# A change to a kernel

A Trainium2 kernel in raw Bass. Each change is traced through the code before it is run; then its result is given, and at the end why.

## The inputs

From the reference program:

~~~python
D_MODEL = 1024
BATCH = 1
SEQ = 256
DEPTH = 2
DEC_BATCH = 1
DEC_SEQ = 32
PAST_LEN = 128
CHUNK = 64
Q_BLOCK = 128
HEAD_DIM = 64
ROPE_THETA = 10000.0
N_HEADS_A = 4
N_KV_A = 2
WINDOW_A = 128
N_HEADS_B = 4
N_IDX_HEADS = 4
IDX_DIM = 64
TOPK_MAX = 256
N_HEADS_C = 4
N_HEADS_D = 4
Q_LORA = 256
KV_LORA = 128
NOPE_DIM = 64
ROPE_DIM = 32
V_DIM_D = 64
D_MIX = (N_HEADS_A + N_HEADS_B + N_HEADS_C) * HEAD_DIM + N_HEADS_D * V_DIM_D
D_FF = 2816
DN_ALPHA = (2 * DEPTH) ** 0.25
DN_BETA = (8 * DEPTH) ** -0.25
LN_EPS = 1e-5
RMS_EPS = 1e-6
IN_SPLITS = (
    N_HEADS_A * HEAD_DIM, N_KV_A * HEAD_DIM, N_KV_A * HEAD_DIM,
    N_HEADS_B * HEAD_DIM, HEAD_DIM, HEAD_DIM,
    N_IDX_HEADS * IDX_DIM, IDX_DIM, N_IDX_HEADS,
    N_HEADS_C * HEAD_DIM, N_HEADS_C * HEAD_DIM, N_HEADS_C * HEAD_DIM,
    Q_LORA, KV_LORA, ROPE_DIM,
)
D_IN = sum(IN_SPLITS)
kernel_name = 'hybrid_streaming_encoder_step'
_drawn_inputs = setup_inputs
def setup_inputs(seed: int = 0) -> dict:
    key = jax.random.key(seed)
    ks = jax.random.split(key, 24)
    def nrm(k, shape, scale):
        return jax.random.normal(k, shape, jnp.float32) * scale
    win = min(WINDOW_A, PAST_LEN)
    return {
        'x_prompt': nrm(ks[0], (BATCH, SEQ, D_MODEL), 1.0),
        'x_sample': nrm(ks[1], (DEC_BATCH, DEC_SEQ, D_MODEL), 1.0),
        'cache_a_k': nrm(ks[2], (DEPTH, DEC_BATCH, win, N_KV_A, HEAD_DIM), 1.0),
        'cache_a_v': nrm(ks[3], (DEPTH, DEC_BATCH, win, N_KV_A, HEAD_DIM), 1.0),
        'cache_b_k': nrm(ks[4], (DEPTH, DEC_BATCH, PAST_LEN, HEAD_DIM), 1.0),
        'cache_b_v': nrm(ks[5], (DEPTH, DEC_BATCH, PAST_LEN, HEAD_DIM), 1.0),
        'cache_b_kidx': nrm(ks[6], (DEPTH, DEC_BATCH, PAST_LEN, IDX_DIM), 1.0),
        'cache_c_k': nrm(ks[7], (DEPTH, DEC_BATCH, PAST_LEN, N_HEADS_C, HEAD_DIM), 1.0),
        'cache_c_v': nrm(ks[8], (DEPTH, DEC_BATCH, PAST_LEN, N_HEADS_C, HEAD_DIM), 1.0),
        'cache_d_ckv': nrm(ks[9], (DEPTH, DEC_BATCH, PAST_LEN, KV_LORA), 1.0),
        'cache_d_krope': nrm(ks[10], (DEPTH, DEC_BATCH, PAST_LEN, ROPE_DIM), 1.0),
        'ln_g': 1.0 + nrm(ks[11], (DEPTH, 3, D_MODEL), 0.02),
        'ln_b': nrm(ks[12], (DEPTH, 3, D_MODEL), 0.02),
        'ffn_gate': nrm(ks[13], (DEPTH, 2, D_MODEL, D_FF), D_MODEL ** -0.5),
        'ffn_up': nrm(ks[14], (DEPTH, 2, D_MODEL, D_FF), D_MODEL ** -0.5),
        'ffn_down': nrm(ks[15], (DEPTH, 2, D_FF, D_MODEL), DN_BETA * D_FF ** -0.5),
        'w_in': nrm(ks[16], (DEPTH, D_MODEL, D_IN), D_MODEL ** -0.5),
        'attn_sinks': nrm(ks[17], (DEPTH, N_HEADS_A), 0.5),
        'g_cq': 1.0 + nrm(ks[18], (DEPTH, Q_LORA), 0.02),
        'g_ckv': 1.0 + nrm(ks[19], (DEPTH, KV_LORA), 0.02),
        'w_uq': nrm(ks[20], (DEPTH, Q_LORA, N_HEADS_D * (NOPE_DIM + ROPE_DIM)), Q_LORA ** -0.5),
        'w_ukv': nrm(ks[21], (DEPTH, KV_LORA, N_HEADS_D * (NOPE_DIM + V_DIM_D)), KV_LORA ** -0.5),
        'w_o': nrm(ks[22], (DEPTH, D_MIX, D_MODEL), DN_BETA * D_MIX ** -0.5),
    }
def setup_inputs(seed=0):
    import zlib
    import numpy as np
    out = dict(_drawn_inputs(seed))
    spreads = {}
    factors = {'cache_c_k': 4.801,
     'cache_d_krope': 3.36,
     'attn_sinks': 54.134,
     'g_cq': 8.0,
     'g_ckv': 2.867}
    for name, (base, spread) in spreads.items():
        noise = np.random.default_rng([zlib.crc32(name.encode()), seed]).standard_normal(out[name].shape)
        drawn = base * np.exp(spread * noise) if base else spread * noise
        out[name] = __import__('jax').numpy.asarray(drawn.astype(out[name].dtype))
    for name, factor in factors.items():
        out[name] = (out[name] * factor).astype(out[name].dtype)
    return out
~~~

## The kernel

This version passes the check below. Parts that the changes do not touch are left out, as marked.

~~~python
from contextlib import ExitStack
import concourse.bass as bass
from concourse import mybir
ALU = mybir.AluOpType
ACT = mybir.ActivationFunctionType
F32 = mybir.dt.float32
F32R = mybir.dt.float32r
BF16 = mybir.dt.bfloat16
AX_X = mybir.AxisListType.X
P = 128
DEPTH = 2
D_MODEL, D_FF = 1024, 2816
SEQ, DEC, PAST = 256, 32, 128
TOK = SEQ + DEC
KEYS = TOK + PAST
SKEYS = PAST + DEC
KD = D_MODEL // P
# ... lines 18 to 21 left out
V_TOK = 484
# ... lines 23 to 27 left out
CH = 2048
# ... lines 29 to 31 left out
FFN_CHUNKS = GU_CHUNKS + DOWN_CHUNKS
# ... lines 33 to 35 left out
FFN0_AT, MIX_AT = 0, FFN_CHUNKS
WO_AT = MIX_AT + MIX_CHUNKS
FFN1_AT = WO_AT + WO_CHUNKS
LAYER_CHUNKS = FFN1_AT + FFN_CHUNKS
TM_AT = MIX_AT + 2
# ... lines 41 to 50 stand in the diff
def fm_local(i):
    return MIX_AT + i + (TM_CHUNKS if i >= 2 else 0)
def fm_chunk(local):
    return local - MIX_AT - (TM_CHUNKS if local >= TM_AT else 0)
def chunk_width(local):
# ... lines 56 to 58 left out
    if TM_AT <= local < TM_AT + TM_CHUNKS:
        return 4 * V_TOK
    if MIX_AT <= local < WO_AT - 1:
        return 8 * P * len(FM_TILES[fm_chunk(local)])
# ... lines 63 to 66 left out
KI, KB, KA, CKV, KC, KR = 0, 1, 2, 3, 4, 6
FM_TILES = ((0, 1), (2, 3), (4, 5), (6, 7), (8, 9), (10, 11), (12,), (13,), (14,))
# ... lines 69 to 71 left out
ROPED = 5
# ... lines 73 to 76 left out
WO_ROW = {"A": 0, "B": 1, "C": 2, "D": 3}
SWAP_AT = (0, 4, 0, 6)
D_SWAP = 1
TM_BANK = (2, 3, 6)
PV_BANK = (0, 4, 2, 0)
WO_PARTS = (("C", "A"), ("B", "D"))
SLOT = {"A": lambda h: h, "C": lambda h: h, "B": lambda h: 2 * (h % 2) + h // 2, "D": lambda h: 2 * (h % 2) + h // 2}
def tile_bank(t):
    return (0, 1, 4, 5)[t] if t < 4 else 7 - t % 2
def encoder_program(nc, weights, x_in, ln_gb, rms_g, sinks, k_cache, v_cache, tables, mats, masks, kr_tables,
                    out_y, out_k, out_ka, out_v, out_vs, out_va):
    ctx = ExitStack()
    with ctx:
# ... lines 90 to 100 left out
        raw, _ = sb("raw", [P, NRAW, CH])
        w_high, _ = sb("w_high", [P, NSPLIT, CH], F32R)
        w_low, _ = sb("w_low", [P, NSPLIT, CH], F32R)
        hT, _ = sb("hT", [P, KD, TOK])
        x_high, _ = sb("x_high", [P, KD, TOK], F32R)
        x_low, _ = sb("x_low", [P, KD, TOK], F32R)
        z_at = at[0]
        z, _ = sb("z", [P, KD, TOK])
        rope_x, e = sb("rope_x", [P, 2, 2, TOK], offset=z_at)
        rope_a, e = sb("rope_a", [P, 2, TOK], offset=e)
        rope_b, e = sb("rope_b", [P, 2, TOK], offset=e)
        tab, _ = sb("tab", [P, 2, 2, TOK])
        mat, _ = sb("mat", [P, 7, P])
        kr_tab, _ = sb("kr_tab", [P, 2, 3, 16])
        msk, _ = sb("msk", [P, 1024], BF16)
        gb, _ = sb("gb", [P, DEPTH, 3, 2, KD])
        rg, _ = sb("rg", [P, DEPTH, 3])
        snk, _ = sb("snk", [P, DEPTH, 9])
        eps, _ = sb("eps", [P, 1])
        c_z, _ = sb("c_z", [P, 4, 448], offset=at[0])
        oc_high, e = sb("oc_high", [P, 2, TOK], F32R, offset=at[0])
        oc_low, _ = sb("oc_low", [P, 2, TOK], F32R, offset=e)
        zsq, _ = sb("zsq", [P, 2, TOK])
        zsum, _ = sb("zsum", [P, 2, TOK])
        zsqsum, _ = sb("zsqsum", [P, 2, TOK])
        rstd, _ = sb("rstd", [P, TOK])
        msq, _ = sb("msq", [P, TOK])
        var, _ = sb("var", [P, TOK])
        qs, _ = sb("qs", [P, 2, P])
# ... lines 130 to 132 left out
        silu_g, e = sb("silu_g", [P, 2, TOK], offset=e)
# ... lines 134 to 136 left out
        minus_mean, e = sb("minus_mean", [P, TOK], offset=e)
        shift, e = sb("shift", [P, 2, 2], offset=e)
        ends = [e]
        qT, e = sb("qT", [P, 8, TOK], offset=phase_at)
        kT, e = sb("kT", [P, 7, KEYS], offset=e)
# ... lines 142 to 150 left out
        v_tok, e = sb("v_tok", [P, 3, V_TOK], offset=e)
# ... lines 152 to 165 left out
        ps = ctx.enter_context(nc.psum_tensor("ps", [P, 8, 512], F32))
# ... lines 167 to 174 left out
        m_blk0, m_a1, m_c1 = msk[:, 0:128], msk[:, 128:384], msk[:, 384:640]
        m_strict, id_bf = msk[:, 640:896], msk[:, 896:1024]
        rep_bf, _ = sb("rep_bf", [32, P], BF16, offset=max(ends))
        def sem(name):
            return ctx.enter_context(nc.semaphore(name))
        const_landed = sem("const_landed")
# ... lines 181 to 187 left out
        low_ready = sem("low_ready")
        chunk_used = sem("chunk_used")
# ... lines 190 to 201 left out
        early_read, early_scaled = sem("early_read"), sem("early_scaled")
# ... lines 203 to 205 left out
        values_copied = sem("values_copied")
        v_parts_ready, v_parts_copied, v_added = sem("v_parts_ready"), sem("v_parts_copied"), sem("v_added")
        half_ready, proj_copied = sem("half_ready"), sem("proj_copied")
        swapped = sem("swapped")
        roped = sem("roped")
# ... lines 211 to 223 left out
        kr_roped, kr_projected, kr_copied, k_shared = sem("kr_roped"), sem("kr_projected"), sem("kr_copied"), sem("k_shared")
# ... lines 225 to 235 left out
        def gate_bank(t):
            return (0, 6, 4)[t % 3]
# ... lines 238 to 243 left out
        def next_chunks(n):
            return (n // 3 + (n % 3 == 2)) * LAYER_CHUNKS + (MIX_AT, FFN1_AT, FFN0_AT)[n % 3]
        def early_before(n):
            return EARLY.index(n)
# ... lines 248 to 265 left out
        def _(sp):
# ... lines 267 to 295 left out
        def _(pool):
            pool.wait_ge(raw_landed[1], 16)
            for dst, src in ((tab, tables), (mat, mats), (gb, ln_gb), (rg, rms_g), (snk, sinks), (kr_tab, kr_tables)):
                pool.dma_start(dst[:], src).then_inc(const_landed, 16)
            pool.dma_start(msk[:, 0:1024], masks[:, 0:1024]).then_inc(const_landed, 16)
            pool.dma_start(rep_bf[:, :], masks[0:32, 1024:1152]).then_inc(const_landed, 16)
            links = [0]
            def link(ins):
                links[0] += 1
                ins.then_inc(pool_link, 1)
                pool.wait_ge(pool_link, links[0])
            def square_sums(n):
                for q in (1, 2):
                    pool.wait_ge(zsq_ready, 5 * n + q + 1)
                    pool.tensor_tensor(zsqsum[:, :, :], zsqsum[:, :, :], zsq[:, :, :], ALU.add).then_inc(zsq_added, 1)
                    pool.wait_ge(zsq_added, squares_added(n, q))
                link(pool.tensor_tensor(zsqsum[:, 0, :], zsqsum[:, 0, :], zsqsum[:, 1, :], ALU.add))
                pool.wait_ge(zsq_ready, 5 * n + 4)
                pool.tensor_tensor(zsqsum[:, 0, :], zsqsum[:, 0, :], zsq[:, 0, :], ALU.add).then_inc(zsqsum_ready, 1)
            def low(l, local):
                c = l * LAYER_CHUNKS + local
                r, wh, wl = chunk(local)
                pool.wait_ge(low_ready, c)
                pool.wait_ge(high_ready, c + 1)
                for i in range(4):
                    n = slice(512 * i, 512 * i + 512)
                    ins = pool.tensor_tensor(wl[:, n], r[:, n], wh[:, n].bitcast(F32), ALU.subtract)
                ins.then_inc(low_ready, 1)
            for l in range(DEPTH):
                square_sums(3 * l)
# ... lines 326 to 334 stand in the diff
                pool.wait_ge(cache_landed, 32 * (l + 1))
                pool.dma_start(out_va[l], v_past[32:128, 0:128]).then_inc(stored, 16)
                pool.wait_ge(k_shared, 2 * (l + 1))
                pool.wait_ge(latent_ready, 2 * (l + 1))
                pool.wait_ge(proj_copied, TILES * l + T_CKV + 1)
                pool.wait_ge(kr_copied, l + 1)
                pool.dma_start(out_k[l, :, 0:KR, :], kT[:, 0:KR, 0:TOK]).then_inc(stored, 16)
# ... lines 342 to 344 left out
                pool.dma_start(out_k[l, 64:96, KR, :], kT[64:96, KR, 0:TOK]).then_inc(stored, 16)
                low(l, WO_AT + 3)
                low(l, WO_AT + 4)
                pool.dma_start(out_ka[l], kT[:, KA, TOK + 32:KEYS]).then_inc(stored, 16)
# ... lines 349 to 352 left out
        def _(pe):
            links = [0]
            def link(mm):
                links[0] += 1
                mm.then_inc(pe_link, 1)
                pe.wait_ge(pe_link, links[0])
# ... lines 359 to 362 left out
            def ffn(l, i):
                f, base = 2 * l + i, (FFN0_AT, FFN1_AT)[i]
                event = 3 * l + (0, 2)[i]
                def gate_up(t, k, m=0):
                    _, wh, wl = (a.rearrange("p (g k n) -> p g k n", g=2, k=KD) for a in chunk(base + t))
# ... lines 368 to 381 left out
                def first_two(k):
                    pe.wait_ge(x_high_ready, KD * event + k + 1)
                    both = []
                    for t in (1, 2):
                        _, wh, wl = (a.rearrange("p (g k n) -> p g k n", g=2, k=KD) for a in chunk(base + t))
# ... lines 387 to 417 left out
                for q in range(4):
# ... lines 419 to 421 left out
                    for third, n in enumerate(DOWN_SPLIT):
                        local = base + GU_CHUNKS + 3 * q + third
                        _, wh, wl = (a.rearrange("p (f n) -> p f n", f=n) for a in chunk(local))
                        pe.wait_ge(low_ready, l * LAYER_CHUNKS + local + 1)
# ... lines 426 to 437 left out
                        mm.then_inc(chunk_used, 1)
            def stats(n):
                if n == 0:
                    pe.wait_ge(const_landed, 8 * 16)
                first = (0 if n not in EARLY else EARLY_MIX if n % 3 == 1 else EARLY_FFN)
# ... lines 443 to 449 left out
                pe.wait_ge(z_ready, 5 * (n + 1))
                pe.matmul(mean, ones, z[:, 7, :], start=False, stop=True, skip_group_check=True).then_inc(mean_ready, 1)
                pe.wait_ge(zsq_ready, 5 * (n + 1))
                pe.matmul(square, ones, zsq[:, 1, :], start=False, stop=True, skip_group_check=True).then_inc(stat_ready, 1)
# ... lines 454 to 462 stand in the diff
                if k == 0:
                    pe.wait_ge(low_ready, c + 1)
                    pe.wait_ge(z_ready, 5 * n + 3)
                pe.wait_ge(zx_low_ready, KD * early_before(n) + k + 1)
# ... lines 467 to 474 stand in the diff
                    mm = pe.matmul(ps[:, bank + j, 0:TOK], swap_a, rope_x[:, r % 2, j, :], start=True, stop=True)
                mm.then_inc(swapped, 1)
            def head(h):
                return slice(64 * (h % 2), 64 * (h % 2) + 64)
            def key_rotation(l):
                pe.wait_ge(kr_roped, l + 1)
                for b, (lo, hi) in enumerate(((0, 128), (128, 256), (256, 288))):
                    for h in range(4):
                        mm = pe.matmul(ps[32 * h:32 * h + 32, 3, lo:hi], kr_t[0:hi - lo, b, :, :].rearrange("p h n -> p (h n)"),
                                       ident[0:hi - lo, 0:hi - lo], start=True, stop=True, skip_group_check=True)
                mm.then_inc(kr_projected, 1)
            def logits(q, k, pair, half):
                return qT[head(half), QI + pair, q], kT[head(half), KI, k]
            def indexer_second_block(l):
                pe.wait_ge(k_shared, 2 * l + 1)
                pe.wait_ge(roped, ROPED * l + 2)
                pe.wait_ge(cache_landed, 32 * (l + 1))
                for pair in range(2):
                    for half in range(2):
                        q, k = logits(slice(128, 256), slice(0, 256), pair, half)
                        mm = pe.matmul(ps[:, 4 + half, 256 * pair:256 * pair + 256], q, k, start=True, stop=True,
                                       skip_group_check=True)
                mm.then_inc(logits_ready, 1)
# ... lines 498 to 504 left out
            def indexer_first_block(l):
                for pair in range(2):
                    for half in range(2):
                        q, k = logits(slice(0, 128), slice(0, 128), pair, half)
                        pe.matmul(ps[:, half, 128 * pair:128 * pair + 128], q, k, start=True, stop=True,
                                  skip_group_check=True)
                sample_logits(0, 256)
# ... lines 512 to 544 left out
            def scores_d():
# ... lines 546 to 571 left out
                for pairs, last in ((nope, False), (turned, True)):
                    for lo, hi, keys in ((256, 384, slice(TOK, KEYS)), (384, 416, slice(SEQ, TOK))):
                        for (i, g), (q, k) in zip(slots, pairs):
                            rows = 32 * (2 * g + i)
# ... lines 576 to 578 left out
            def bcast(m, n):
                return m.rearrange("p (o k) -> p o k", o=1).to_broadcast([P, n, m.shape[-1]])
# ... lines 581 to 605 left out
            def weighted(l, run):
# ... lines 607 to 614 left out
                outs = [ps[64 * (h % 2):64 * (h % 2) + 64, PV_BANK[run] + h // 2, :] for h in range(4)]
                slot = [SLOT[name](h) for h in range(4)]
                for h, o in enumerate(outs):
                    v0, v1, _, _ = values(name, h)
                    if name == "C":
                        a0, a1, _, _ = c_parts(h)
# ... lines 621 to 629 left out
                for past in (True, False):
                    for h, o in enumerate(outs):
# ... lines 632 to 634 left out
                        else:
                            rows, at_ = (P, 1536) if past else (32, 1664)
# ... lines 637 to 654 left out
            def out_projection(l, local, side, bank, rows, tiles=(0, 1)):
                _, wh, wl = (a.rearrange("p (k n) -> p k n", k=4) for a in chunk(local))
# ... lines 657 to 665 left out
            def c_scores(l):
# ... lines 667 to 677 left out
                for i in range(2):
                    for lo, hi, keys, toks in ((0, 256, slice(0, 128), slice(0, 256)), (256, 384, slice(128, 256), slice(128, 256)),
                                               (384, 416, slice(TOK, KEYS), slice(SEQ, TOK)),
                                               (416, 448, slice(SEQ, TOK), slice(SEQ, TOK))):
                        rows = keys.stop - keys.start
                        for g in range(2):
                            mm = pe.matmul(ps[0:rows, 2 + 2 * i + g, lo:hi], kT[head(g), KC + i, keys], qT[head(g), QC + i, toks],
# ... lines 685 to 692 left out
                              skip_group_check=True)
                    mm = pe.matmul(ps[:, 2 + h, 384:416], minus_ones, c_z[:, h, 416:448], start=False, stop=True,
                                   skip_group_check=True)
                mm.then_inc(c_sum_ready, 1)
            def mixer(l):
# ... lines 698 to 718 stand in the diff
                    return (a.rearrange("p (k n) -> p k n", k=4)[:, k % 4, :] for a in chunk(TM_AT + k // 4)[1:])
                def token_major(k):
# ... lines 721 to 728 stand in the diff
                        pe.matmul(out, x_high[:, k, toks], wl, start=False, stop=False, skip_group_check=True)
                        mm = pe.matmul(out, x_low[:, k, toks], wh, start=False, stop=(k == KD - 1), skip_group_check=True)
                    if k % 4 == 3:
                        mm.then_inc(chunk_used, 1)
                def sample_tokens():
                    pe.wait_ge(h_ready, KD * event)
                    for k in range(KD):
                        w = chunk(TM_AT + k // 4)[0].rearrange("p (k n) -> p k n", k=4)[:, k % 4, :]
                        rows = slice(32 * (k % 4), 32 * (k % 4) + 32)
                        mm = pe.matmul(ps[rows, TM_BANK[2], 0:V_TOK], hT[:, k, SEQ:TOK], w, start=(k < 4), stop=(k >= 4),
                                       skip_group_check=True)
                    mm.then_inc(v_parts_ready, 1)
                def project(i):
                    wh, wl = weights_of(i)
                    pe.wait_ge(low_ready, l * LAYER_CHUNKS + fm_local(i) + 1)
                    for j, t in enumerate(FM_TILES[i]):
                        if t == 5:
                            pe.wait_ge(values_copied, 3 * (l + 1))
                        if t > 5:
                            pe.wait_ge(proj_copied, TILES * l + t - 1)
# ... lines 749 to 751 left out
                        mm.then_inc(chunk_used if t == FM_TILES[i][-1] else half_ready, 1)
                        after_tile(t)
                def after_tile(t):
# ... lines 755 to 764 left out
                    if t == 11:
                        c_sums(l)
                        pe.wait_ge(roped, ROPED * l + 3)
# ... lines 768 to 771 left out
                    if t == 12:
                        pe.wait_ge(c_weights_ready, l + 1)
                        scores(0, halves(QA, KA, True), window_hidden, second_hidden, (qs[:, 0, :], kT[:, KA, :]))
                        pe.wait_ge(latent_rstd_ready, 2 * l + 1)
                        weighted(l, 0)
                    if t == 14:
# ... lines 778 to 795 stand in the diff
                _, wh, wl = chunk(local)
                uqh, uql = (a[:, 0:768].rearrange("p (k n) -> p k n", k=2) for a in (wh, wl))
                ukh, ukl = (a[:, 768:1280] for a in (wh, wl))
                def d_queries(j, bank):
# ... lines 800 to 803 left out
                def d_values(bank):
                    for half in range(2):
                        lo, rows = ((0, 128), (128, 128), (256, 32), (288, 128))[2 * (bank - 4) + half]
                        xh, xl = ckv_high[:, lo:lo + rows], ckv_low[:, lo:lo + rows]
                        out = ps[0:rows, bank, 256 * half:256 * half + 256]
# ... lines 809 to 813 left out
                pe.wait_ge(low_ready, l * LAYER_CHUNKS + local + 1)
# ... lines 815 to 823 left out
                pe.matmul(ps[:, D_SWAP, 0:TOK], swap_r, rope_x[:, 0, 0, :], start=True, stop=True).then_inc(swapped, 1)
# ... lines 825 to 867 left out
        def _(act):
            links = [0]
            def link(ins):
                links[0] += 1
                ins.then_inc(act_link, 1)
                act.wait_ge(act_link, links[0])
            split = [1]
            def high_until(n):
                while split[0] < min(n, DEPTH * LAYER_CHUNKS):
                    high_part(split[0])
                    split[0] += 1
            def high_part(c, m=0):
                r, wh, _ = chunk(c % LAYER_CHUNKS)
# ... lines 881 to 884 left out
            def ffn(l, i):
# ... lines 886 to 904 left out
                for t in range(ALONE):
                    if f > 0 and t == 0:
                        act.wait_ge(early_scaled, early_before(3 * l + 2 * i - 1) + 1)
                        act.activation(silu_g[:, 0, :], silu_g[:, 0, :], ACT.Silu, bias=shift[:, 0, 1:2]).then_inc(silu_ready, 1)
# ... lines 909 to 917 left out
                for q in range(4):
                    for third in range(3):
                        high_until(base + GU_CHUNKS + 3 * q + third + NSPLIT)
                    square(3 * l + (0, 2)[i], q)
            def early_high(n, j):
                if n in EARLY:
                    act.activation(zx_high[:, j, 0:TOK], z[:, j, :], ACT.Copy,
                                   scale=gb[:, n // 3, n % 3, 0, j:j + 1]).then_inc(zx_high_ready, 1)
            def square(n, q):
# ... lines 927 to 932 stand in the diff
                    early_high(n, 1)
                else:
                    if q > 1:
                        act.wait_ge(zsq_added, squares_added(n, q - 1))
# ... lines 937 to 946 left out
            def norm(n):
                l, which = n // 3, n % 3
                act.wait_ge(mean_ready, n + 1)
                act.activation(msq[:, :], stat_banks(n)[0], ACT.Square, scale=1.0 / D_MODEL).then_inc(msq_ready, 1)
                if n in EARLY:
                    act.activation(minus_mean[:, :], stat_banks(n)[0], ACT.Copy, scale=-1.0 / D_MODEL).then_inc(mean_copied, 1)
                    high_until(next_chunks(n) + NSPLIT)
                act.wait_ge(var_ready, n + 1)
                link(act.activation(rstd[:, :], var[:, :], ACT.Ln))
                act.activation(rstd[:, :], rstd[:, :], ACT.Exp, scale=-0.5).then_inc(rstd_ready, 1)
                if n < 3 * DEPTH - 1:
                    for j in range(1, KD):
                        act.wait_ge(norm_ready, KD * n + j + 1)
                        act.activation(x_high[:, j, :], z[:, j, :], ACT.Identity,
# ... lines 961 to 966 stand in the diff
                    act.activation(hT[:, j, :], z[:, j, :], ACT.Identity,
                                   bias=gb[:, l, which, 1, j:j + 1]).then_inc(h_ready, 1)
            def softmax(l, s, scale):
                b1, b0 = SCORES_AT[s], SCORES_AT[s] + 2
                pr, neg, total = prob[:, s % 2, :], neg_m[:, s % 2, :], sums[:, s % 2, :]
                act.wait_ge(max_ready, 2 * (3 * l + s) + 1)
                for h in range(4):
                    ins = act.activation(pr[:, 512 + 256 * h:768 + 256 * h], ps[:, b1 + h // 2, 256 * (h % 2):256 * (h % 2) + 256],
                                         ACT.Exp, bias=neg[:, h:h + 1], scale=scale, accum_out=total[:, h:h + 1])
# ... lines 976 to 985 left out
            def copy_t(l, s):
                for g in ((0, 1, 2) if s == 0 else (0, 2)):
# ... lines 988 to 990 left out
                    act.activation(probT[:, 512 * g:512 * g + 512], ps[:, T_BANK[s][g], :], ACT.Copy).then_inc(t_copied_act, 1)
            def out_high(l, run):
                act.wait_ge(weighted_ready, 4 * l + run + 1)
                act.activation(o_halves(RUN[run])[0], ps[:, PV_BANK[run]:PV_BANK[run] + 2, 0:TOK],
                               ACT.Copy).then_inc(o_high_ready, 1)
            def mixer(l):
                base = l * LAYER_CHUNKS + MIX_AT
                def finished(t):
                    i = [t in tile for tile in FM_TILES].index(True)
                    if t == FM_TILES[i][-1]:
                        act.wait_ge(chunk_used, l * LAYER_CHUNKS + fm_local(i) + 1)
                    else:
                        act.wait_ge(half_ready, PAIRS * l + i + 1)
                def copy(dst, t, scale=1.0):
                    finished(t)
                    act.activation(dst, ps[:, tile_bank(t), 0:TOK], ACT.Copy, scale=scale).then_inc(proj_copied, 1)
                def squared(dst, t):
                    finished(t)
                    return act.activation(dst, ps[:, tile_bank(t), 0:TOK], ACT.Square)
                def to_rope(r, j):
                    if r >= 2:
                        act.wait_ge(roped, ROPED * l + r - 1)
                    copy(rope_x[:, r % 2, j, :], ROPES[r][0] + j)
                def latent_rstd(r):
                    act.wait_ge(latent_summed, 2 * l + r + 1)
                    out = (msq, var)[r]
                    link(act.activation(out[:, :], ps[:, r, 0:TOK], ACT.Ln, bias=eps[:, :],
                                        scale=1.0 / (Q_LORA, KV_LORA)[r]))
# ... lines 1019 to 1041 stand in the diff
                act.wait_ge(logits_ready, 3 * l + 3)
                act.activation(relu_s[1], ps[0:32, 0:2, 0:160], ACT.Relu).then_inc(relu_ready, 1)
                copy(kT[:, KC, 0:TOK], T_KC)
                high_until(base + 7)
                copy(kT[:, KC + 1, 0:TOK], T_KC + 1)
                high_until(base + 8)
                act.wait_ge(kr_projected, l + 1)
                act.activation(kT[:, KR, 0:TOK], ps[:, 3, 0:TOK], ACT.Copy).then_inc(kr_copied, 1)
                for j in range(2):
                    copy(qT[:, QC + j, :], T_QC + j, 0.125)
                high_until(base + 9)
                act.wait_ge(c_scores_ready, l + 1)
                link(act.activation(c_z[:, :, :], z4, ACT.Abs))
                to_rope(2, 0)
                link(act.activation(c_z[:, :, :], c_z[:, :, :], ACT.Exp, scale=-1.0))
                act.activation(c_z[:, :, :], c_z[:, :, :], ACT.Ln, bias=1.0).then_inc(c_log_ready, 1)
# ... lines 1058 to 1125 left out
        def _(dve):
            links = [0]
            def link(ins):
                links[0] += 1
                ins.then_inc(dve_link, 1)
                dve.wait_ge(dve_link, links[0])
            split = [1]
            def low_until(n):
                while split[0] < min(n, DEPTH * LAYER_CHUNKS):
                    c = split[0]
                    if by_pool(c):
                        split[0] += 1
                        continue
                    if by_pool(c - 1):
                        dve.wait_ge(low_ready, c)
                    low_part(c)
                    split[0] += 1
            def low_part(c, m=0):
                r, wh, wl = chunk(c % LAYER_CHUNKS)
                dve.wait_ge(high_ready, TURN * m + (c + 1))
                dve.tensor_tensor(wl, r, wh.bitcast(F32), ALU.subtract).then_inc(low_ready, 1)
            def low_half(c, half):
# ... lines 1148 to 1150 left out
                r, wh, wl = (a.rearrange("p (h n) -> p h n", h=2)[:, half, :] for a in chunk(c % LAYER_CHUNKS))
# ... lines 1152 to 1155 left out
                ins = dve.tensor_tensor(wl, r, wh.bitcast(F32), ALU.subtract)
# ... lines 1157 to 1159 left out
            def ffn(l, i):
# ... lines 1161 to 1178 left out
                def early_gate():
# ... lines 1180 to 1182 left out
                    for g, out in ((0, silu_g[:, 0, :]), (1, gated[:, 0, :])):
                        ins = dve.scalar_tensor_tensor(out=out, in0=minus_mean[:, :], scalar=shift[:, g, 0:1],
# ... lines 1185 to 1212 left out
            def residual(n, q, used, after):
# ... lines 1214 to 1217 left out
                for tiles in ((2 * q, 2),) if q < 3 else ((6, 1), (7, 1)):
# ... lines 1219 to 1224 left out
                    if n % 3 == 1:
                        dve.tensor_tensor(zt, zt, out, ALU.add).then_inc(z_ready, 1)
                    else:
                        dve.scalar_tensor_tensor(out=zt, in0=hT[:, at_:at_ + count, :], scalar=DN_ALPHA,
                                                 in1=out, op0=ALU.mult, op1=ALU.add).then_inc(z_ready, 1)
                    if at_ == 6:
                        dve.wait_ge(z_ready, 5 * n + 4)
                        dve.tensor_tensor(zsum[:, 0, :], zsum[:, 0, :], z[:, 6, :], ALU.add).then_inc(zsum_ready, 1)
# ... lines 1233 to 1243 left out
                link(dve.tensor_tensor(zsum[:, :, :], z[:, 0:2, :] if q == 1 else zsum[:, :, :], zq, ALU.add))
                if q == 2:
                    link(dve.tensor_tensor(zsum[:, 0, :], zsum[:, 0, :], zsum[:, 1, :], ALU.add))
                if n % 3 == 1 and q == 1:
                    low_half(after, 0)
                if n % 3 != 1 or q == 1:
                    early_low(n, q)
            def early_low(n, q):
# ... lines 1252 to 1257 stand in the diff
                                      zx_high[:, :, TOK:ZW].rearrange("p k c -> p c k").bitcast(F32), ALU.subtract)
                for j in (2 * q, 2 * q + 1):
                    dve.wait_ge(zx_high_ready, KD * early_before(n) + j + 1)
                    dve.scalar_tensor_tensor(out=zx_low[:, j, 0:TOK], in0=z[:, j, :], scalar=gb[:, l, which, 0, j:j + 1],
# ... lines 1262 to 1269 stand in the diff
                        dve.tensor_tensor(z[:, j, :], minus_mean[:, :], z[:, j, :], ALU.add).then_inc(centered, 1)
                        return
                    dve.scalar_tensor_tensor(out=z[:, j, :], in0=stat_banks(n)[0], scalar=-1.0 / D_MODEL, in1=z[:, j, :],
                                             op0=ALU.mult, op1=ALU.add).then_inc(centered, 1)
                def scale(j):
                    dve.wait_ge(centered, KD * n + j + 1)
                    dve.scalar_tensor_tensor(out=z[:, j, :], in0=z[:, j, :], scalar=gb[:, l, which, 0, j:j + 1],
                                             in1=rstd[:, :], op0=ALU.mult, op1=ALU.mult).then_inc(norm_ready, 1)
                def high_first():
                    if n == 3 * DEPTH - 1:
                        return
                    dve.wait_ge(norm_ready, KD * n + 1)
                    dve.tensor_scalar(x_high[:, 0, :], z[:, 0, :], gb[:, l, which, 1, 0:1], None, ALU.add)                       .then_inc(x_high_ready, 1)
# ... lines 1283 to 1289 left out
                if n in EARLY:
                    dve.wait_ge(mean_copied, early_before(n) + 1)
# ... lines 1292 to 1296 left out
                dve.tensor_scalar(var[:, :], var[:, :], 0.0, LN_EPS, ALU.max, ALU.add).then_inc(var_ready, 1)
# ... lines 1298 to 1311 left out
            def key_rotation(l):
                for rows in (slice(32, 64), slice(64, 128)):
                    ins = dve.memset(v_tok[rows, 2, V_R:V_TOK], 0.0)
                link(ins)
                dve.wait_ge(values_copied, 3 * (l + 1))
                x = v_tok[:, :, V_R:V_TOK].rearrange("p b (h n) -> p b h n", h=2)
                cos, sin = kr_tab[:, 0, :, :], kr_tab[:, 1, :, :]
                for h in range(2):
                    dve.tensor_tensor(kr_a[:, :, h, :], x[:, :, h, :], cos, ALU.mult)
                for h in range(2):
                    ins = dve.tensor_tensor(kr_b[:, :, h, :], x[:, :, 1 - h, :], sin, ALU.mult)
                link(ins)
                dve.tensor_tensor(kr_t[:, :, 0, :], kr_a[:, :, 0, :], kr_b[:, :, 0, :], ALU.subtract)
                dve.tensor_tensor(kr_t[:, :, 1, :], kr_a[:, :, 1, :], kr_b[:, :, 1, :], ALU.add).then_inc(kr_roped, 1)
# ... lines 1326 to 1329 left out
            def rope_rest(l, r):
                dve.wait_ge(swapped, ROPED * l + r + 1)
                link(dve.tensor_tensor(rope_b[:, :, :], ps[:, SWAP_AT[r]:SWAP_AT[r] + 2, 0:TOK],
                                       tab[:, 1, 1:2, :].to_broadcast([P, 2, TOK]), ALU.mult))
                tile = ROPES[r][1]
                if tile is None:
                    dve.tensor_tensor(kT[0:64, KI, 0:TOK], rope_a[0:64, 0, :], rope_b[0:64, 0, :], ALU.add)
                    dve.tensor_tensor(kT[64:128, KB, 0:TOK], rope_a[64:128, 0, :], rope_b[64:128, 0, :], ALU.add)
                    ins = dve.tensor_tensor(kT[:, KA, 0:TOK], rope_a[:, 1, :], rope_b[:, 1, :], ALU.add)
                else:
                    if r >= 2:
                        for g in range(2):
                            rows = slice(64 * g, 64 * g + 64)
                            dve.tensor_tensor(qs[rows, r - 2, 64 * g:64 * g + 64].rearrange("p (i t) -> p i t", i=2),
                                              rope_a[rows, :, SEQ:TOK], rope_b[rows, :, SEQ:TOK], ALU.add)
                    ins = dve.tensor_tensor(qT[:, tile:tile + 2, :], rope_a[:, :, :], rope_b[:, :, :], ALU.add)
                ins.then_inc(roped, 1)
                dve.wait_ge(roped, ROPED * l + r + 1)
# ... lines 1348 to 1362 left out
            def fixed_choice():
                dve.memset(s_rest[32:64, :], HIDE)
                dve.memset(s_rest[64:128, 128:160], HIDE)
                dve.tensor_copy(hide_b[0:64, 0:128], m_blk0[0:64, :])
            def indexer(l, g):
                dve.wait_ge(relu_ready, 3 * l + g + 1)
                at_ = [SLOT["B"](h) for h in range(4)]
                if g == 0:
                    for h in range(4):
                        weigh(l, s_blk1, m_c1, relu_l[:, 256 * at_[h]:256 * at_[h] + 256], h, 1, slice(0, P))
                if g == 1:
                    for h in range(4):
                        weigh(l, s_blk0, None, relu_0[64:128, 128 * at_[h]:128 * at_[h] + 128], h, 0, slice(64, P))
                if g > 0:
                    for i in range(2):
                        weigh(l, s_smp, None, relu_s[g - 1][:, 160 * i:160 * i + 160], 2 * (g - 1) + i, 2, slice(0, 32))
                dve.sem_inc(scored, 1)
            top_rounds = [s_blk1] * (TOPK_PROMPT // 8) + [s_rest] * (TOPK_SAMPLE // 8) + \
                [s_blk0] * ((TOPK_PROMPT - TOPK_SAMPLE) // 8)
            def choose(first, last):
                for s in top_rounds[first:last]:
                    rows = slice(64, P) if s is s_blk0 else slice(0, P)
# ... lines 1385 to 1391 left out
            def largest(l, s, scale):
# ... lines 1393 to 1407 left out
                if s == 0:
                    dve.wait_ge(max_ready, 2 * (3 * l + s + 1))
                    dve.tensor_tensor(top_s[:, :], sk, neg, ALU.add).then_inc(sink_ready, 1)
# ... lines 1411 to 1422 left out
            def copy_t(l, s):
                for g in ((3,) if s == 0 else (1, 3)):
# ... lines 1425 to 1430 left out
                    else:
                        link(dve.tensor_copy(probT[:, 1536:1664], ps[:, bank, 0:128]))
                        dve.tensor_copy(probT[0:32, 1664:1792], ps[0:32, bank, 128:256]).then_inc(t_copied_dve, 1)
            def out_low(l, run):
                dve.wait_ge(o_high_ready, 4 * l + run + 1)
# ... lines 1436 to 1455 stand in the diff
                choose(1, 2)
                choose(2, 3)
                choose(3, 4)
                low_until(base + 8)
                low_until(base + 9)
# ... lines 1461 to 1468 left out
                dve.scalar_tensor_tensor(out=c_z[:, :, :], in0=ps[:, 2:6, 0:448], scalar=0.0, in1=c_z[:, :, :],
                                         op0=ALU.max, op1=ALU.add).then_inc(softplus_ready, 1)
# ... lines 1471 to 1478 left out
                dve.wait_ge(proj_copied, TILES * l + T_CQ + 2)
                for j in range(2):
                    ins = dve.scalar_tensor_tensor(out=cq_x[:, j, :], in0=cq_x[:, j, :], scalar=rg[:, l, j:j + 1],
# ... lines 1482 to 1559 left out
def _pack_weights(ins, np):
# ... lines 1561 to 1575 left out
    for l in range(DEPTH):
        for i, base in enumerate((FFN0_AT, FFN1_AT)):
# ... lines 1578 to 1599 left out
        for part, names in enumerate(WO_PARTS):
            rows = np.concatenate([np.arange(256 * WO_ROW[name], 256 * WO_ROW[name] + 256) for name in names])
# ... lines 1602 to 1610 left out
    for which, half in ((0, 16), (1, 32)):
# ... lines 1612 to 1640 left out
def kernel(**inputs):
# ... lines 1642 to 1645 left out
    ins = {k: np.asarray(v) for k, v in inputs.items()}
# ... lines 1647 to 1664 left out
    outs = {"out_y": (P, KD, TOK), "out_k": (DEPTH, P, 7, TOK), "out_ka": (DEPTH, P, 96),
# ... lines 1666 to 1685 left out
~~~

## The check

Each version is built for the chip and then run in the instruction-level simulator with its race detector on. The run must end, and the outputs must be finite and agree with the reference within bounds. A version can fail by a data race, a semaphore race, a deadlock, NaN or inf, wrong values, a read of memory that it has not written, or a refusal by the build. The simulator fills memory that was never written with NaN and refuses most reads of bytes that still belong to an earlier tile. The race detector takes semaphore waits and drains, with what follows from them, as order. Queue order serves between TensorE's matmuls and transposes, except in the row-tile case below; on another engine it does not order a compute instruction's write after an earlier compute instruction's read, whatever the distance. It also counts as data races, when nothing orders them, two engines on one PSUM bank and 32-partition quadrant, reads included; two matmuls from different row tiles of one tiling mode into one bank and quadrant; and two Pool instructions in which different Q7 cores both read or both write the same 16 partitions, the cores being counted from each operand's start partition. A wait on an engine's compute instruction covers its earlier compute instructions. Most reads of SBUF or PSUM bytes last written under another tensor's name are refused, padding included.

## Change 1, to the kernel above

~~~diff
--- before.py
+++ after.py
@@ -41,10 +41,9 @@
 POOL_LOW = tuple(range(WO_AT, FFN1_AT + 1))
 NRAW, NSPLIT = 3, 3
 TURN, ALONE = 6, 4
-KEEP_CLOCK = 8
 TURNS = (GU_CHUNKS - ALONE) // TURN
 assert TURNS * TURN + ALONE == GU_CHUNKS and TURN % NRAW == 0 and TURN % NSPLIT == 0
-EARLY = (1, 2, 4)
+EARLY = (0, 1, 2, 3, 4)
 EARLY_FFN, EARLY_MIX = 1, 3
 ZW = SEQ + DEC + 2
 assert LAYER_CHUNKS % NRAW == 0 and LAYER_CHUNKS % NSPLIT == 0
@@ -326,9 +325,6 @@
                 pool.wait_ge(chunk_used, l * LAYER_CHUNKS + FFN_CHUNKS)
                 pool.dma_start(kT[:, :, TOK:KEYS], k_cache[l]).then_inc(cache_landed, 16)
                 pool.dma_start(v_past[:, :], v_cache[l]).then_inc(cache_landed, 16)
-                pool.wait_ge(roped, ROPED * l + 2)
-                pool.tensor_copy(kT[64:128, KI, 0:TOK], kT[0:64, KI, 0:TOK]).then_inc(k_shared, 1)
-                pool.tensor_copy(kT[0:64, KB, 0:TOK], kT[64:128, KB, 0:TOK]).then_inc(k_shared, 1)
                 pool.wait_ge(values_copied, 3 * (l + 1))
                 pool.dma_start(out_v[l], v_tok[:, 0:2, 0:448]).then_inc(stored, 16)
                 pool.dma_start(out_vs[l], v_tok[0:32, 2, 0:448]).then_inc(stored, 16)
@@ -454,9 +450,6 @@
                 if n in EARLY:
                     for k in range(first, KD):
                         early_tile(n, k)
-                elif n < 3 * DEPTH - 1:
-                    for _ in range(KEEP_CLOCK):
-                        pe.matmul(ps[:, 5, :], id_bf, bcast(m_blk0, 4), start=True, stop=True)
             def early_tile(n, k):
                 c = next_chunks(n)
                 _, wh, wl = (a.rearrange("p (g k n) -> p g k n", g=2, k=KD) for a in chunk(c % LAYER_CHUNKS))
@@ -467,8 +460,8 @@
                 for g in range(2):
                     mm = three(ps[:, gate_bank(0) + g, 0:ZW], wh[:, g, k, :], wl[:, g, k, :], zx_high[:, k, :], zx_low[:, k, :],
                                k == 0, k == KD - 1)
-                if k == KD - 1:
-                    mm.then_inc(chunk_used, 1)
+                    if k == KD - 1 and (g == 1 or n % 3 == 0):
+                        mm.then_inc(chunk_used if g == 1 else half_ready, 1)
             def swap(l, r, bank):
                 pe.wait_ge(proj_copied, TILES * l + ROPES[r][0] + 2)
                 for j in range(2):
@@ -698,21 +691,18 @@
                 event = 3 * l + 1
                 def weights_of(i):
                     return (a.rearrange("p (j k n) -> p j k n", j=len(FM_TILES[i]), k=KD) for a in chunk(fm_local(i))[1:])
-                def first_four(k):
+                def first_pair(k):
+                    wh, wl = weights_of(1)
                     pe.wait_ge(x_high_ready, KD * event + k + 1)
-                    both = []
-                    for i in range(2):
-                        wh, wl = weights_of(i)
-                        if k == 0:
-                            pe.wait_ge(low_ready, l * LAYER_CHUNKS + fm_local(i) + 1)
-                        for j, t in enumerate(FM_TILES[i]):
-                            out = ps[:, tile_bank(t), 0:TOK]
-                            pe.matmul(out, wh[:, j, k, :], x_high[:, k, :], start=(k == 0), stop=False, skip_group_check=True)
-                            pe.matmul(out, wl[:, j, k, :], x_high[:, k, :], start=False, stop=False, skip_group_check=True)
-                            both.append((out, wh[:, j, k, :], j))
+                    if k == 0:
+                        pe.wait_ge(low_ready, l * LAYER_CHUNKS + fm_local(1) + 1)
+                    outs = [ps[:, tile_bank(t), 0:TOK] for t in FM_TILES[1]]
+                    for j, out in enumerate(outs):
+                        pe.matmul(out, wh[:, j, k, :], x_high[:, k, :], start=(k == 0), stop=False, skip_group_check=True)
+                        pe.matmul(out, wl[:, j, k, :], x_high[:, k, :], start=False, stop=False, skip_group_check=True)
                     pe.wait_ge(x_low_ready, KD * event + k + 1)
-                    for out, wh, j in both:
-                        mm = pe.matmul(out, wh, x_low[:, k, :], start=False, stop=(k == KD - 1), skip_group_check=True)
+                    for j, out in enumerate(outs):
+                        mm = pe.matmul(out, wh[:, j, k, :], x_low[:, k, :], start=False, stop=(k == KD - 1), skip_group_check=True)
                         if k == KD - 1:
                             mm.then_inc(half_ready if j == 0 else chunk_used, 1)
                 def token_weights(k):
@@ -721,8 +711,6 @@
                     wh, wl = token_weights(k)
                     if k % 4 == 0:
                         pe.wait_ge(low_ready, l * LAYER_CHUNKS + TM_AT + k // 4 + 1)
-                    if k == 4:
-                        sample_tokens()
                     for b in range(2):
                         out, toks = ps[:, TM_BANK[b], 0:V_TOK], slice(128 * b, 128 * b + 128)
                         pe.matmul(out, x_high[:, k, toks], wh, start=(k == 0), stop=False, skip_group_check=True)
@@ -778,18 +766,21 @@
                         pe.wait_ge(o_low_ready, 4 * l + 1)
                         pe.wait_ge(latent_squared, 2 * (l + 1))
                         pe.matmul(ps[:, 1, 0:TOK], ones, ckv_sq, start=True, stop=True).then_inc(latent_summed, 1)
-                for k in range(KD):
-                    first_four(k)
-                for k in range(KD):
+                for k in range(3):
+                    first_pair(k)
                     token_major(k)
-                    if k == 1:
+                for k in range(3, KD):
+                    first_pair(k)
+                for k in range(3, KD):
+                    token_major(k)
+                    if k == 5:
                         swap(l, 0, SWAP_AT[0])
-                    if k == 4:
-                        swap(l, 1, SWAP_AT[1])
+                swap(l, 1, SWAP_AT[1])
+                sample_tokens()
+                indexer_second_block(l)
+                indexer_first_block(l)
                 pe.wait_ge(v_parts_copied, l + 1)
                 pe.matmul(ps[0:32, TM_BANK[2], 0:V_TOK], add_four, v_parts, start=True, stop=True).then_inc(v_added, 1)
-                indexer_second_block(l)
-                indexer_first_block(l)
                 for i in range(2, FM_CHUNKS):
                     project(i)
                 local = WO_AT - 1
@@ -927,6 +918,8 @@
                 act.wait_ge(z_ready, 5 * n + q + 1)
                 if q == 0:
                     act.activation(zsqsum[:, :, :], z[:, 0:2, :], ACT.Square).then_inc(zsq_ready, 1)
+                    if n == 0:
+                        act.wait_ge(const_landed, 8 * 16)
                     if n in EARLY:
                         act.activation(zx_high[:, :, TOK:ZW].rearrange("p k c -> p c k"), gb[:, n // 3, n % 3, :, :], ACT.Copy)
                     early_high(n, 0)
@@ -961,6 +954,8 @@
                                        bias=gb[:, l, which, 1, j:j + 1]).then_inc(x_high_ready, 1)
                         if which > 0 and j == 4:
                             act.preload_act_table_set("silu_and_others")
+                        if which == 0 and j == 3:
+                            high_until(next_chunks(n) + NSPLIT + 1)
                     high_until(next_chunks(n) + NSPLIT + (n in EARLY))
                 for j in range(KD):
                     act.wait_ge(norm_ready, KD * n + j + 1)
@@ -1019,23 +1014,25 @@
                     act.activation(out[:, :], out[:, :], ACT.Exp, scale=-0.5).then_inc(latent_rstd_ready, 1)
                 z4 = ps[:, 2:6, 0:448]
                 act.wait_ge(h_ready, KD * (3 * l + 1))
-                to_rope(0, 0)
-                to_rope(0, 1)
+                act.wait_ge(early_scaled, early_before(3 * l) + 1)
+                for j in range(2):
+                    act.activation(rope_x[:, 0, j, :], silu_g[:, j, :], ACT.Identity,
+                                   bias=shift[:, j, 1:2]).then_inc(proj_copied, 1)
                 to_rope(1, 0)
-                high_until(base + 4)
+                to_rope(1, 1)
                 high_until(base + 5)
-                to_rope(1, 1)
+                act.wait_ge(chunk_used, base + 4)
+                for b in (1, 0):
+                    act.activation(v_tok[:, b, :], ps[:, TM_BANK[b], 0:V_TOK], ACT.Copy).then_inc(values_copied, 1)
+                act.wait_ge(roped, ROPED * l + 2)
+                act.activation(kT[64:128, KI, 0:TOK], kT[0:64, KI, 0:TOK], ACT.Copy).then_inc(k_shared, 1)
                 act.wait_ge(v_parts_ready, l + 1)
                 act.activation(v_parts, ps[:, TM_BANK[2], 0:V_TOK], ACT.Copy).then_inc(v_parts_copied, 1)
-                high_until(base + 6)
-                act.wait_ge(chunk_used, base + 4)
-                for b in (1, 0, 2):
-                    rows = 32 if b == 2 else 128
-                    if b == 2:
-                        act.wait_ge(v_added, l + 1)
-                    act.activation(v_tok[0:rows, b, :], ps[0:rows, TM_BANK[b], 0:V_TOK], ACT.Copy).then_inc(values_copied, 1)
+                act.activation(kT[0:64, KB, 0:TOK], kT[64:128, KB, 0:TOK], ACT.Copy).then_inc(k_shared, 1)
                 act.wait_ge(logits_ready, 3 * l + 1)
                 act.activation(relu_l[:, :], ps[:, 4:6, :], ACT.Relu).then_inc(relu_ready, 1)
+                act.wait_ge(v_added, l + 1)
+                act.activation(v_tok[0:32, 2, :], ps[0:32, TM_BANK[2], 0:V_TOK], ACT.Copy).then_inc(values_copied, 1)
                 act.wait_ge(logits_ready, 3 * l + 2)
                 act.activation(relu_0, ps[:, 0:2, 0:256], ACT.Relu)
                 act.activation(relu_s[0], ps[0:32, 0:2, 256:416], ACT.Relu).then_inc(relu_ready, 1)
@@ -1252,6 +1249,8 @@
                 if n not in EARLY:
                     return
                 l, which = n // 3, n % 3
+                if n == q == 0:
+                    dve.wait_ge(const_landed, 8 * 16)
                 if q == 0:
                     dve.wait_ge(zx_high_ready, KD * early_before(n) + 1)
                     dve.tensor_tensor(zx_low[:, :, TOK:ZW].rearrange("p k c -> p c k"), gb[:, l, which, :, :],
@@ -1262,8 +1261,6 @@
                                              in1=zx_high[:, j, 0:TOK].bitcast(F32), op0=ALU.mult,
                                              op1=ALU.subtract).then_inc(zx_low_ready, 1)
             def norm(n):
-                if n == 0:
-                    dve.wait_ge(const_landed, 8 * 16)
                 l, which = n // 3, n % 3
                 def center(j):
                     if n in EARLY:
@@ -1436,20 +1433,32 @@
                 high, low = o_halves(RUN[run])
                 dve.tensor_tensor(low, ps[:, PV_BANK[run]:PV_BANK[run] + 2, 0:TOK], high.bitcast(F32),
                                   ALU.subtract).then_inc(o_low_ready, 1)
+            def early_queries(l):
+                n = 3 * l
+                dve.wait_ge(chunk_used, l * LAYER_CHUNKS + MIX_AT + 1)
+                link(dve.tensor_copy(shift[:, :, :], ps[:, gate_bank(0):gate_bank(0) + 2, TOK:ZW]))
+                for j in range(2):
+                    ins = dve.scalar_tensor_tensor(out=silu_g[:, j, :], in0=minus_mean[:, :], scalar=shift[:, j, 0:1],
+                                                   in1=ps[:, gate_bank(0) + j, 0:TOK], op0=ALU.mult, op1=ALU.add)
+                ins.then_inc(early_read, 1)
+                dve.wait_ge(early_read, early_before(n) + 1)
+                dve.tensor_tensor(silu_g[:, :, :], silu_g[:, :, :],
+                                  rstd[:, :].rearrange("p (o t) -> p o t", o=1).to_broadcast([P, 2, TOK]),
+                                  ALU.mult).then_inc(early_scaled, 1)
             def mixer(l):
                 base = l * LAYER_CHUNKS + MIX_AT
-                low_until(base + 3)
                 low_until(base + 4)
+                early_queries(l)
                 rope_first(l, 0)
+                fixed_choice()
                 rope_rest(l, 0)
                 rope_first(l, 1)
-                fixed_choice()
+                rope_rest(l, 1)
                 low_until(base + 5)
-                rope_rest(l, 1)
+                indexer(l, 0)
+                key_rotation(l)
+                indexer(l, 1)
                 low_until(base + 6)
-                key_rotation(l)
-                indexer(l, 0)
-                indexer(l, 1)
                 low_until(base + 7)
                 indexer(l, 2)
                 choose(0, 1)
~~~

### Trace

1. The diff, in order.
- `KEEP_CLOCK` goes; `EARLY` becomes (0, 1, 2, 3, 4).
- Pool loses the wait on `roped` and both `k_shared` copies of `kT`.
- `stats` loses the bank 5 filler matmuls.
- `early_tile` adds `half_ready` at g=0 when n % 3 == 0.
- `first_four` becomes `first_pair` (chunk MIX_AT+1, banks 4 and 5), interleaved with `token_major` (banks 2 and 3).
- `sample_tokens` (bank 6, raw chunks) and both indexer blocks move.
- ACT `square` and DVE `early_low` gain `const_landed` waits; DVE `norm` loses its own.
- ACT `norm` adds a `high_until`; ACT `mixer` builds `rope_x` from `silu_g` and takes over the `k_shared` copies.
- DVE gains `early_queries` and a new mixer order.

2. Event counts. `early_before` now gives 0 to 4. `ffn` waits for `early_scaled` at n = 1, 2, 4, so 2, 3, 5. Increments come from n=0, 1, 2, 3, 4 in turn, the new ones from `early_queries`. `mean_copied` and `zx_high_ready` (8 per event) follow the same index. The numbers agree.

3. Can the early chunk miscount? `next_chunks(0)` = MIX_AT and `next_chunks(3)` = LAYER_CHUNKS + MIX_AT. That chunk has tiles 0 and 1, width 2048, so "g k n" and "j k n" are the same split. At k=7, g=0 raises `half_ready` to PAIRS*l+1 and g=1 raises `chunk_used` to MIX_AT+1. `first_pair(7)` then gives +2 for each. `token_major(3)` comes after `first_pair(7)`, giving MIX_AT+3, and k=7 gives MIX_AT+4. Trips 0 to 2 of `token_major` raise nothing. The order of chunks is kept.

4. Constants. ACT waits `const_landed` 128 before its first `gb` read at n=0, q=0; six plus two DMAs give 8*16. DVE waits at `n == q == 0` in `early_low`; its q=0 call site is among the lines left out, but `zx_low[TOK:ZW]` is written only in that branch. PE keeps its wait in `stats(0)`.

5. Weight slots. ACT at `j == 3` does `high_until(MIX_AT+4)`: local chunk MIX_AT+3 replaces MIX_AT's slot, needing the early tiles finished. PE runs those in `stats`, depending only on work ahead of `norm`, the earlier zx writes among it, so `norm` cannot close a circle. By the end of DVE's `low_until(base + 4)` both token chunks are supplied, before `early_queries` waits for `chunk_used` MIX_AT+1.

6. Formula. `zx` columns 288 and 289 hold gain and bias. `shift` gets W·g and W·b from banks 0 and 1. `silu_g` = W·(gz) − mean·W·g, times `rstd`, then ACT adds `shift[:, j, 1:2]`. That equals the projection of the normalised input, unscaled, as `to_rope` had it. `link` covers the pointer scalar and `early_read` covers the product. `rstd` was waited for in `norm`.

7. Does ACT overwrite z too early through `rope_x`? The old path followed PE's use of x_low. Now ACT waits for `h_ready`, its own z reads, and for `early_scaled`, which sits after `norm` on DVE and covers its z accesses. This closes.

8. Banks. `swap(0)` writes 0 and 1 after `proj_copied` 2, which follows `early_scaled` and thus DVE's reads. `swap(1)` writes 4 and 5 after `proj_copied` 4. `indexer_second_block` writes 4 and 5 after `roped` 2, so `rope_rest(1)` has read them, and the same wait frees 0 and 1 for the first block. `token_major(0)` reaches 2 and 3 after `x_high_ready`, hence after statistics were read. The stat banks' definition is left out; `ffn` treats n=0 as it treats n=2 in the printed lines.

9. Shared keys. ACT waits `roped` 2, copies KI, raises `k_shared` to 2l+1, later KB to 2l+2. PE's `indexer_second_block` needs the first, Pool's `out_k` the second. ACT may read partitions 0-63 of SBUF and write 64-127. Pool's lost `roped` wait is reached through `k_shared`.

10. Is `v_tok` read too early by `indexer(0)`, now ahead of `key_rotation`? V_TOK = 484 = 448 + 4 + 32, so head weights plausibly sit there. Block 1 was copied by ACT before `relu_l`; the wait on `relu_ready` covers earlier ACT instructions. `indexer(1)` with block 2 still follows `key_rotation`, which waits for all three copies.

11. ACT writes `v_tok` after `chunk_used` base+4. PE raises that after `swap(0)`, itself after the `proj_copied` from reading `silu_g`; even an overlap of the two would be ordered.

12. Lost `high_until(base + 6)`. DVE's `low_until(base + 6)` waits for chunk base+5, made in ACT's `high_until(base + 7)` after the KC copy. That copy needs `project(2)`: chunk base+4, already split by `low_until(base + 5)`. Any wait there for `values_copied` 3 is met earlier on ACT, whose `v_added` wait needs only PE work already issued. No circle.

13. `sample_tokens` reads raw chunks TM_AT and TM_AT+1, now after both `chunk_used` increments. If the SP loader relied on `chunk_used` instead of `v_parts_ready`, a refill would race. The loader is left out, so this stays a risk without a printed fault.

14. `v_parts` is now read by PE possibly after `relu_l` is written, since ACT waits for `v_added` later. Whether the two share bytes is left out. The cache DMAs into `kT` and `v_past` may also run while `zx` is live; `kT` spans bytes 9216 to 20864 of the phase area, and the place of `zx` is left out.

15. The printed counts, banks and waits agree. The riskiest new access is ACT's write of `rope_x` over z, closed by the `early_scaled` wait. The unseen raw refill and overlays of step 14 are the remaining doubt, with a data race as the likeliest failure. The forecast is a pass.

Verdict before the run: it passes the check (chance of passing: 71 in 100).

### Result

The version passed the check. It also gave the right result on a Trainium2 chip.

## Why change 1 passed

A near version failed with a data race:

~~~text
PsumBankConflict: PSUM bank conflict (core 0): Activation READ(ps) and the earlier PE WRITE(ps) both use PSUM bank 5, partitions 0-31, and nothing orders them: the earlier instruction is PE instruction #1708 and engine Activation is only synchronized with PE instructions through #1707.
Prior Instruction I-2031 :  PE Matmult out=[dt.float32@ps_set+2560:[[4096, 128], [1, 288]]] in=[dt.float32r@x_low_54_set+2016:[[2304, 128], [1, 288]], dt.float32r@w_high_50_set+6016:[[6144, 128], [1, 128]]] start_tensor_calc=False stop_tensor_calc=True tile_size=(128, 128) tile_position=(0, 0)  update:S[chunk_used]++1
[cut]
~~~

From that version to this one:

~~~diff
--- before.py
+++ after.py
@@ -767,10 +767,10 @@
                         pe.wait_ge(latent_squared, 2 * (l + 1))
                         pe.matmul(ps[:, 1, 0:TOK], ones, ckv_sq, start=True, stop=True).then_inc(latent_summed, 1)
-                for k in range(4):
+                for k in range(3):
                     first_pair(k)
                     token_major(k)
-                for k in range(4, KD):
+                for k in range(3, KD):
                     first_pair(k)
-                for k in range(4, KD):
+                for k in range(3, KD):
                     token_major(k)
                     if k == 5:
~~~

The easiest place to break is the order of `chunk_used` increments. That semaphore is a bare count, so `finished(3)`, waiting for `fm_local(1) + 1` = MIX_AT+2 (plus the layer's offset), is right only if `first_pair(7)` makes that increment. `early_tile` makes MIX_AT+1. `for k in range(3):` stops the interleave before `token_major(3)`, whose `if k % 4 == 3` also increments, so `first_pair(7)` comes first and `token_major(3)` makes MIX_AT+3.

The near version used `range(4)`. `token_major(3)` then ran before `first_pair(7)` and made MIX_AT+2. ACT's `to_rope(1, 1)` could read bank 5 while PE still wrote it. The message fits: `ps_set+2560` is 5·512, bank 5; `x_low_54_set+2016` is 7·288, k=7; the matmul is the one that updates `chunk_used`. ACT was ordered only through #1707, likely the j=0 matmul that raises `half_ready` for `to_rope(1, 0)`.

The count rule comes from the code. That two engines may not meet on one bank and quadrant comes from the message and from the Trainium skill's PSUM page, which describes a hardware collision. The near version on a chip: not run. The passing version gave the right result there.

The trace in hindsight. The forecast was right. Step 3 decided it: it ran the increments in order and found `first_pair(7)` ahead of `token_major(3)`. It did not name the waiter, `finished(3)` at MIX_AT+2, which is what makes the order matter. Steps 8, 13 and 14 rested partly on left-out lines: the stat banks, the raw loader, and the places of `v_parts` and zx; step 4 on a left-out call site and step 10 on a "plausibly" about the `v_tok` columns. The pass shows no race from the refill or the overlays in the simulator. The right result on the chip shows no harm in that run, but does not by itself prove those orders.

To carry over. When a change interleaves two loops that raise the same counting semaphore, list every increment in issue order and check that each waiter's number is reached by its own producer or a later compute instruction of that engine, not by an increment of the other loop's that comes before it.
